# Two-layer mixer network with product-key expert lookup and final norm

A Trainium2 kernel in raw Bass, and a series of changes to it. Each change is traced through the code, then its result is given.

SP loads the constants, the 256 tokens and, per layer, `cols`, `rows`, `keysT` and 19 weight blocks through the eight slots of `wring`. In each of two layers the engines normalise, project and mix the tokens, add the result to `h`, normalise again, and score `NKEY` keys for each half-query of eight heads. For each head and token block VectorE's `top` picks 16 expert ids, GpSimd gathers their rows into `uring` and `vring`, `use` forms dots against the normalised tokens in PSUM banks 0 to 3, and TensorE accumulates weighted `vring` rows into banks 4 to 7. Semaphores wrapped in `Signal` order the engines: a wait's threshold is `layer * per_layer + k + start`, so increments per layer must equal `per_layer`. Drains stand between dependent instructions of one engine.

## The inputs

The reference program's inputs, by name, type and shape:

~~~text
x: float32 [1, 256, 1024]
norm1_g: float32 [2, 1024]
w_in: float32 [2, 1024, 2824]
gdn_conv_w: float32 [2, 4, 768]
gdn_a_log: float32 [2, 4]
gdn_dt_bias: float32 [2, 4]
gdn_norm_g: float32 [2, 64]
s5_lambda_re: float32 [2, 16, 64]
s5_lambda_im: float32 [2, 16, 64]
s5_b_re: float32 [2, 16, 64, 16]
s5_b_im: float32 [2, 16, 64, 16]
s5_c_re: float32 [2, 16, 16, 64]
s5_c_im: float32 [2, 16, 16, 64]
s5_d: float32 [2, 256]
s5_log_step: float32 [2, 16]
s5_glu_w: float32 [2, 256, 512]
s5_glu_b: float32 [2, 512]
diff_lq1: float32 [2, 64]
diff_lk1: float32 [2, 64]
diff_lq2: float32 [2, 64]
diff_lk2: float32 [2, 64]
diff_norm_g: float32 [2, 128]
w_out: float32 [2, 1024, 1024]
norm2_g: float32 [2, 1024]
peer_wq: float32 [2, 1024, 1024]
peer_keys: float32 [2, 8, 2, 128, 64]
peer_u: float32 [2, 16384, 1024]
peer_v: float32 [2, 16384, 1024]
final_g: float32 [1024]
~~~

## The kernel

This version passes the check below. Parts that the changes do not touch are left out, as marked.

~~~python
from contextlib import ExitStack
import numpy as np
import concourse.bass as bass
from concourse import mybir
P = 128
D = 1024
KT = D // P
SEQ = 256
TB = SEQ // P
DEPTH = 2
HEADS = 4
DK = 64
CONV = 4
QKV = 3 * HEADS * DK
CT = QKV // P
GROUPS, GCH, NSTATE = 16, 16, 64
ROUNDS = 3
MT = GROUPS * NSTATE // P
DV2 = 128
PH = 8
NKEY = 128
TOPK = 16
NEXP = NKEY * NKEY
EPS = 1e-6
BLK = 256
NEG = -1.0e30
LOWEST = -3.0e38
F32 = mybir.dt.float32
U32 = mybir.dt.uint32
ALU = mybir.AluOpType
ACT = mybir.ActivationFunctionType
AX = mybir.AxisListType.X
IN_COLS = {"u": 1032, "qkv0": 0, "qkv1": 256, "qkv2": 512, "z": 768,
           "v0": 2312, "v1": 2568, "q0": 1288, "q1": 1544, "k0": 1800, "k1": 2056}
BLOCKS = list(IN_COLS) + [f"out{i}" for i in range(4)] + [f"wq{i}" for i in range(4)]
NB = len(BLOCKS)
RING = 8
FIRST_SLOT = RING - NB % RING
def slot(n):
    return (n + FIRST_SLOT) % RING
FILLS = ["u", "qkv0", "qkv1", "qkv2", "ab", "z", "v0", "v1", "q0", "q1", "k0", "k1"]
def fields(*pairs):
    at, out = 0, {}
    for name, n in pairs:
        out[name] = (at, at + n)
        at += n
    return out, at
COLS, NCOLS = fields(("g1", KT), ("conv", CT * CONV), ("lre", MT), ("lim", MT), ("lst", MT), ("dsk", 2),
                     ("wab", KT * 8), ("bre", 2 * P), ("bim", 2 * P), ("cre", MT * 32), ("cim", MT * 32),
                     ("glu", 2 * 512))
ROWS, NROWS = fields(("alog", HEADS), ("dt", HEADS), ("gng", DK), ("lq1", 64), ("lk1", 64), ("lq2", 64),
                     ("lk2", 64), ("dng", DV2), ("glb", 512), ("g2", D), ("laminit", 1), ("lamrest", 1),
                     ("expoff", 1), ("pad", 1))
LEVELS = 7
CST, NCST = fields(("ident", P), ("tri", P), ("negT", P), ("negq", P), ("lev", LEVELS * P), ("iota", TOPK))
class Signal:
    def __init__(self, sem, per_layer, start=0):
        self.sem, self.per_layer, self.start = sem, per_layer, start
    def __call__(self, layer, k):
        return self.sem, layer * self.per_layer + (k + self.start)
def build(nc, x, w_blocks, cols_d, rows_d, keys_d, u_tab, v_tab, cst_d, fin_d, out):
    with ExitStack() as ctx:
        _build(nc, ctx, x, w_blocks, cols_d, rows_d, keys_d, u_tab, v_tab, cst_d, fin_d, out)
def _build(nc, ctx, x, w_blocks, cols_d, rows_d, keys_d, u_tab, v_tab, cst_d, fin_d, out):
    def sb(name, shape, dt=F32):
        return ctx.enter_context(nc.sbuf_tensor(name, shape, dt))
    def signal(name, per_layer, start=0):
        return Signal(ctx.enter_context(nc.semaphore(name)), per_layer, start)
# ... lines 69 to 77 left out
    big = sb("big", [P, 2 * 16 * 1024])
    def col(name):
        return cols[:, COLS[name][0]:COLS[name][1]]
    def row(name):
        return rows[:, ROWS[name][0]:ROWS[name][1]]
    def const(name):
        return cst[:, CST[name][0]:CST[name][1]]
# ... lines 85 to 91 left out
    def scratch(n):
        a = taken[0]
        taken[0] += n
        assert taken[0] <= 32768, taken[0]
        return big[:, a:a + n]
# ... lines 97 to 138 left out
    def tiny(n, dt=F32):
        a = sm[0]
        sm[0] += n
        assert sm[0] <= 1024
        return small[:, a:a + n] if dt == F32 else small[:, a:a + n].bitcast(dt)
# ... lines 144 to 172 left out
    MX = (0, 8, 12, 16)
    ps = ctx.enter_context(nc.psum_tensor("ps", [P, 8, 512], F32))
    def bank(i):
        return ps[:, i, :]
# ... lines 177 to 250 left out
    pd_ready = signal("pd_ready", ROUNDS)
    pT_done = signal("pT_done", ROUNDS)
    pT_ready = signal("pT_ready", ROUNDS)
    ao_done = signal("ao_done", TB)
    ao_inv = signal("ao_inv", 1)
    ao_root = signal("ao_root", 1)
    mix_ready = signal("mix_ready", 1)
    proj_done = signal("proj_done", 4)
    resid = signal("resid", 4)
    pq_done = signal("pq_done", 5)
    pq_ready = signal("pq_ready", 5)
    sc_done = signal("sc_done", 5)
    sc_ready = signal("sc_ready", 1 + PH)
    xy_ready = signal("xy_ready", 2)
    y_init = signal("y_init", 1)
    NG = PH * TB
    params_free = signal("params_free", 1, start=1)
    ids_ready = signal("ids_ready", NG)
    top_ready = signal("top_ready", NG)
    gexp_ready = signal("gexp_ready", NG)
    dot_done = signal("dot_done", NG * TOPK, start=TOPK)
    gelu_arg = signal("gelu_arg", NG)
    gelu_tanh = signal("gelu_tanh", NG)
    p_ready = signal("p_ready", NG)
    diag_ready = signal("diag_ready", NG * TOPK)
    v_used = signal("v_used", NG * TOPK, start=TOPK)
    pool_gate = signal("pool_gate", 0)
    final_ss = signal("final_ss", 0)
    final_inv = signal("final_inv", 0)
# ... lines 280 to 282 left out
    def nat_tanh(j):
        return nat[:, :, :].rearrange("p b c -> p (b c)")[:, j * SEQ:(j + 1) * SEQ]
    @block.sync
    def _(sp):
        sp.dma_start(cst[:, :], cst_d).then_inc(cst_in.sem, 16)
        sp.dma_start(h[:, :, :], x.rearrange("o (b p) d -> p (o b) d", p=P)).then_inc(x_in.sem, 16)
        with sp.Fori(0, DEPTH) as layer:
            sp.wait_ge(*params_free(layer, 0))
            sp.dma_start(cols[:, :], cols_d[bass.ds(layer, 1), :, :].rearrange("o p c -> p (o c)")).then_inc(params_in.sem, 16)
            sp.dma_start(rows[:, :], rows_d[bass.ds(layer, 1), :, :].rearrange("o p c -> p (o c)")).then_inc(params_in.sem, 16)
            sp.dma_start(keysT[:, :, :].rearrange("p h n -> p (h n)"),
                         keys_d[bass.ds(layer, 1), :, :].rearrange("o p c -> p (o c)")).then_inc(params_in.sem, 16)
            for n in range(NB):
                if n == 0:
                    sp.wait_ge(*dot_done(layer, 0))
                elif n >= RING:
                    sp.wait_ge(*w_used(layer, n - RING + 1))
                sp.dma_start(wring[:, slot(n), :, :].rearrange("p k c -> p (k c)"),
                             w_blocks[bass.ds(layer * NB + n, 1), :, :].rearrange("o p c -> p (o c)")
                             ).then_inc(w_in[slot(n)].sem, 16)
        sp.wait_ge(*params_free(DEPTH, 0))
        sp.dma_start(row("g2"), fin_d).then_inc(fin_in.sem, 16)
        sp.wait_ge(final_ready.sem, 1)
        sp.dma_start(out.rearrange("o (b p) d -> p (o b) d", p=P), hn[:, :, :]).then_inc(out_done.sem, 16)
        sp.wait_ge(out_done.sem, 16)
    @block.tensor
    def _(pe):
        def mm(o, a, b, start=True, stop=True):
            return nc.tensor.matmul(o, a, b, start=start, stop=stop, skip_group_check=True)
        def turn(o, a):
            return nc.tensor.transpose(o, a, ident)
        def turn_block(src, t):
            for b in range(2):
                for k in range(4):
                    ins = turn(bank(2 * t + b)[:, k * P:(k + 1) * P], src[:, t, (4 * b + k) * P:(4 * b + k + 1) * P])
                ins.then_inc(tr_done.sem, 1)
        def turn_tokens(src, banks):
            for b in range(4):
                for k in range(2):
                    for t in range(TB):
                        ins = turn(bank(banks[b])[:, (2 * k + t) * P:(2 * k + t + 1) * P],
                                   src[:, t, (2 * b + k) * P:(2 * b + k + 1) * P])
                ins.then_inc(tr_done.sem, 1)
        def block_in(layer, n):
            pe.wait_ge(*w_in[slot(n)](layer, 16 * (n // RING + 1)))
        def fill_wait(layer, f):
            prev = f - 4
            if prev >= 0:
                pe.wait_ge(*fill_act(layer, prev + 1))
# ... lines 332 to 356 left out
        def bu(layer, m):
            if m >= 3:
                pe.wait_ge(*bu_used(layer, m - 2))
            r = slice(32 * (m % 4), 32 * (m % 4) + 32)
            for i, name in enumerate(("bre", "bim")):
                ins = mm(bank(m % 3)[:, 256 * i:256 * i + 256],
                         col(name).rearrange("p (c n) -> p c n", c=2)[r, m // 4, :], uT[r, m // 4, :])
            ins.then_inc(bu_done.sem, 1)
        def y_part(layer, m):
            pe.wait_ge(*state_ready(layer, m + 1))
            if m == 0:
                pe.wait_ge(*cz_ready(layer, 1))
            for i, cz in enumerate((cz_re, cz_im)):
                ins = mm(bank(3)[:, 256 * (m // 4):256 * (m // 4) + 256], cz[:, m, :], s5st[:, m % 2, i, :],
                         m % 4 == 0 and i == 0, m % 4 == 3 and i == 1)
            ins.then_inc(y_acc.sem, 1)
# ... lines 373 to 375 left out
        with pe.Fori(0, DEPTH) as layer:
            pe.wait_ge(*hn_ready(layer, 1))
            turn_tokens(hn, (4, 5, 6, 7))
            pe.wait_ge(*params_in(layer, 48))
            pe.wait_ge(*trT_ready(layer, 4))
            fill(layer, 0)
            pe.wait_ge(*fill_act(layer, 1))
# ... lines 383 to 406 left out
            def glu(t):
                for k in range(2):
                    ins = mm(bank(3 + 4 * t), s5w[:, k, t * P:(t + 1) * P],
                             col("glu").rearrange("p (k n) -> p k n", k=2)[:, k, :], k == 0, k == 1)
                ins.then_inc(glu_done.sem, 1)
# ... lines 412 to 454 left out
            def att_turn(r):
                pe.wait_ge(*pd_ready(layer, r + 1))
                if r == 0:
                    pe.wait_ge(*att_max(layer, ROUNDS))
                elif r == 2:
                    pe.wait_ge(*pT_ready(layer, 1))
                for i in range(4):
                    src = (prob0[:, i, 0, :] if r == 0 else
                           prob1[:, 2 * (r - 1) + i // 2, 0, (i % 2) * P:(i % 2 + 1) * P])
                    ins = turn(bank(7 if r == 1 else 3)[:, i * P:(i + 1) * P], src)
                ins.then_inc(pT_done.sem, 1)
            def att_values(t):
                pe.wait_ge(*pT_ready(layer, 2 if t == 0 else 3))
                for hd in range(HEADS):
                    for kb_ in range(t + 1):
                        lhs = pT0[:, hd // 2, hd % 2, :] if t == 0 else pT1[:, hd, kb_, :]
                        ins = mm(bank(7 if t == 0 else 3)[:, hd * P:(hd + 1) * P], lhs,
                                 vbuf[:, kb_, hd * P:(hd + 1) * P], kb_ == 0, kb_ == t)
                ins.then_inc(ao_done.sem, 1)
# ... lines 474 to 491 left out
            def solve(c, rhs):
                for hd in range(HEADS):
                    ins = mm(bank(4 * c)[:, hd * DK:(hd + 1) * DK], TIT[c][:, hd, :], rhs[:, hd * DK:(hd + 1) * DK])
                ins.then_inc(vnew_done.sem, 1)
            def inside(c):
                for hd in range(HEADS):
                    ins = mm(bank(4 * c + 2)[:, hd * DK:(hd + 1) * DK], QK[c][:, hd, :],
                             unew[:, c, hd * DK:(hd + 1) * DK])
                ins.then_inc(gout_done.sem, 1)
# ... lines 501 to 520 left out
            def project(t, half):
                for i in (2 * half, 2 * half + 1):
                    n = BLOCKS.index(f"out{i}")
                    if t == 0:
                        block_in(layer, n)
                    for k in range(KT):
                        ins = mm(bank(4 + 2 * t + half)[:, 256 * (i % 2):256 * (i % 2) + 256],
                                 hnT[:, k, t * P:(t + 1) * P], wring[:, slot(n), k, :], k == 0, k == KT - 1)
                ins.then_inc(proj_done.sem, 1)
            pe.wait_ge(*mix_ready(layer, 1))
            for t in range(TB):
                turn_block(hn, t)
            pe.wait_ge(*trT_ready(layer, 6))
            project(0, 0)
            project(0, 1)
            pe.wait_ge(*trT_ready(layer, 8))
            project(1, 0)
            pe.wait_ge(*hn_ready(layer, 2))
            turn_block(hn, 0)
            pe.wait_ge(*trT_ready(layer, 10))
            n = BLOCKS.index("wq0")
            block_in(layer, n)
# ... lines 543 to 546 left out
            for a in range(2):
                r = slice(64 * a, 64 * a + 64)
                ins = mm(bank(4 + a)[:, 0:NKEY], diag[r, 0, :], keysT[r, 0, :])
            ins.then_inc(sc_done.sem, 1)
            project(1, 1)
            pe.wait_ge(*proj_done(layer, 4))
            pe.sem_inc(w_used.sem, 4)
            pe.wait_ge(*hn_ready(layer, 3))
            turn_block(hn, 1)
            pe.wait_ge(*trT_ready(layer, 12))
            pe.wait_ge(*sc_ready(layer, 1))
            for i in range(4):
                n = BLOCKS.index(f"wq{i}")
# ... lines 560 to 569 left out
                if i >= 1:
                    pe.wait_ge(*sc_ready(layer, 1 + 2 * i))
                for j in range(2):
                    for t in range(TB):
                        for a in range(2):
                            r = slice(64 * a, 64 * a + 64)
                            ins = mm(bank(6 + a)[:, (2 * t + j) * P:(2 * t + j + 1) * P],
                                     qpT[r, 2 * i + j, t * P:(t + 1) * P], keysT[r, 2 * i + j, :])
                ins.then_inc(sc_done.sem, 1)
            pe.wait_ge(*sc_ready(layer, 1 + PH))
            pe.sem_inc(params_free.sem, 1)
            for t in range(TB):
                for j in range(2):
                    ins = mm(bank(4 + 2 * t + j), ident, h[:, t, 512 * j:512 * j + 512])
            ins.then_inc(y_init.sem, 1)
            with pe.Fori(0, PH) as head:
                for t in range(TB):
                    for k in range(TOPK):
                        n = head * (TB * TOPK) + (t * TOPK + k)
                        pe.wait_ge(*v_in[k](layer, (head * TB + t) * 16 + 16))
                        pe.wait_ge(*diag_ready(layer, n + 1))
                        for j in range(2):
                            ins = mm(bank(4 + 2 * t + j), diag[:, k % 4, :], vring[:, k, 512 * j:512 * j + 512],
                                     False, True)
                        ins.then_inc(v_used.sem, 1)
    @block.vector
    def _(dve):
        V = nc.vector
        fence = V.drain
        def norm_tokens(layer, which, c):
            dve.wait_ge(*ss_ready(layer, which))
            V.tensor_scalar(rstd[:, c], ss[:, c], 1.0 / D, EPS, ALU.mult, ALU.add)
            fence()
            V.reciprocal(rstd[:, c], rstd[:, c]).then_inc(inv_ready.sem, 1)
            dve.wait_ge(*rstd_ready(layer, which))
        def bc(a, shape):
            return a.broadcast_to(shape)
        def conv(layer, j):
            dve.wait_ge(*fill_act(layer, 2 + j // 2))
            V.tensor_scalar(convd[:, j, :], raw[:, j, 0:SEQ], convh[:, 4 * j:4 * j + 1], None, ALU.mult)
            for w in range(1, CONV):
                fence()
                ins = V.scalar_tensor_tensor(convd[:, j, :], raw[:, j, w:w + SEQ], convh[:, 4 * j + w:4 * j + w + 1],
                                             convd[:, j, :], ALU.mult, ALU.add)
            ins.then_inc(conv_done.sem, 1)
        def silu(layer, j):
            dve.wait_ge(*conv_tanh(layer, j + 1))
            V.scalar_tensor_tensor(convd[:, j, :], nat_tanh(j), 1.0, convd[:, j, :], ALU.add,
                                   ALU.mult).then_inc(silu_ready.sem, 1)
        dve.wait_ge(cst_in.sem, 16)
        dve.wait_ge(x_in.sem, 16)
        dve.sem_inc(h_ready.sem, 1)
        dve.sem_inc(dot_done.sem, TOPK)
        with dve.Fori(0, DEPTH) as layer:
            norm_tokens(layer, 1, slice(0, TB))
            for t in range(TB):
                ins = V.tensor_scalar(hn[:, t, :], h[:, t, :], rstd[:, t:t + 1], None, ALU.mult)
            ins.then_inc(hn_ready.sem, 1)
            V.memset(raw[:, :, 0:3], 0.0).then_inc(pads_ready.sem, 1)
            dve.wait_ge(*params_in(layer, 48))
            V.tensor_scalar(convh, col("conv"), 0.5, None, ALU.mult)
            dve.wait_ge(*step_ready(layer, 1))
            V.tensor_tensor(xr, col("lre"), stp, ALU.mult)
            V.tensor_tensor(th, col("lim"), stp, ALU.mult)
            fence()
            V.tensor_scalar(xr, xr, -80.0, 80.0, ALU.max, ALU.min)
# ... lines 636 to 664 left out
            V.scalar_tensor_tensor(cosm1, s2, -2.0, s2, ALU.mult, ALU.mult)
            V.tensor_tensor(t2, col("lre"), col("lre"), ALU.mult)
            V.tensor_tensor(t1, col("lim"), col("lim"), ALU.mult)
            fence()
# ... lines 669 to 692 left out
            while n < SEQ:
                pc, psn = pw[0] if n in (1, 4, 16, 64) else pw[1]
                nc_, ns_ = pw[1] if n in (1, 4, 16, 64) else pw[0]
                A = s5a.rearrange("p (m t) -> p m t", m=MT)[:, :, 0:n]
                B = s5b.rearrange("p (m t) -> p m t", m=MT)[:, :, 0:n]
# ... lines 698 to 728 left out
            for m in range(MT):
                dve.wait_ge(*bu_done(layer, m + 1))
                o = bank(m % 3).rearrange("p (r t) -> p r t", r=2)
                A = s5a[:, 0:512].rearrange("p (r t) -> p r t", r=2)
                B = s5b[:, 0:512].rearrange("p (r t) -> p r t", r=2)
                R = s5a[:, 512:1024].rearrange("p (r t) -> p r t", r=2)
                S = s5b[:, 512:1024].rearrange("p (r t) -> p r t", r=2)
# ... lines 736 to 816 left out
            dve.wait_ge(*glu_done(layer, 1))
            V.tensor_tensor(s5a[:, 0:512], bank(3), row("glb"), ALU.add).then_inc(glu_pre.sem, 1)
            dve.wait_ge(*z_tanh(layer, 1))
            V.scalar_tensor_tensor(glu_t, glu_t, 1.0, zbuf, ALU.add, ALU.mult)
# ... lines 821 to 839 left out
            def glu_second():
                dve.wait_ge(*glu_done(layer, 2))
                V.tensor_tensor(s5b[:, 0:512], bank(7), row("glb"), ALU.add).then_inc(glu_pre.sem, 1)
            def glu_out():
                for t in range(TB):
                    s = s5a if t == 0 else s5b
                    dve.wait_ge(*glu_tanh(layer, t + 1))
                    V.tensor_scalar(s[:, 256:512], s[:, 256:512], 0.5, 0.5, ALU.mult, ALU.add)
                    fence()
                    V.tensor_tensor(hn[:, t, 256:512], s[:, 0:256], s[:, 256:512], ALU.mult)
                fence()
            def probs_of(r):
                return prob0 if r == 0 else prob1[:, 2 * r - 2:2 * r]
# ... lines 853 to 953 left out
            dve.wait_ge(*ao_root(layer, 1))
            V.tensor_scalar(dss, dss, row("lamrest"), None, ALU.mult)
            fence()
            for t in range(TB):
                for hd in range(HEADS):
                    a = ao[:, t, hd * P:(hd + 1) * P]
                    V.scalar_tensor_tensor(a, a, dss[:, 4 * t + hd:4 * t + hd + 1], row("dng"), ALU.mult, ALU.mult)
            dve.wait_ge(*go_root(layer, 1))
            for t in range(TB):
                o4 = og[:, t, :].rearrange("p (h d) -> p h d", h=HEADS)
                V.tensor_tensor(o4, o4, bc(gss[:, t, :][:, :, None], [P, HEADS, DK]), ALU.mult)
                fence()
                V.tensor_tensor(o4, o4, bc(row("gng")[:, None, :], [P, HEADS, DK]), ALU.mult)
            fence()
            V.tensor_tensor(hn[:, :, 0:256], og, glu_t, ALU.mult)
            V.drain().then_inc(mix_ready.sem, 1)
            def second_norm(t):
                for half in range(2):
                    dve.wait_ge(*proj_done(layer, 2 * t + half + 1))
                    hh = h[:, t, 512 * half:512 * half + 512]
                    V.tensor_tensor(hh, hh, bank(4 + 2 * t + half), ALU.add).then_inc(resid.sem, 1)
                norm_tokens(layer, 2 + t, slice(t, t + 1))
                dve.wait_ge(*trT_ready(layer, 8))
                V.scalar_tensor_tensor(hn[:, t, :], h[:, t, :], rstd[:, t:t + 1], row("g2"), ALU.mult,
                                       ALU.mult).then_inc(hn_ready.sem, 1)
            second_norm(0)
            def top(layer, head, t, lead=False):
                dve.wait_ge(*sc_ready(layer, 1 if lead else head + 2))
                if lead:
                    V.tensor_copy(expoff, row("expoff"))
                else:
                    V.tensor_copy(scur, scores[:, t, bass.ds(head, 1), :].rearrange("p o (a n) -> p (o a) n", a=2))
                fence()
                for a in range(2):
                    V.max(sv[:, a, 0:8], scur[:, a, :])
                fence()
                for a in range(2):
                    V.max_index(si[:, a, 0:8], sv[:, a, 0:8], scur[:, a, :])
                    V.match_replace(scur2[:, a, :], sv[:, a, 0:8], scur[:, a, :], LOWEST)
                fence()
                for a in range(2):
                    V.max(sv[:, a, 8:16], scur2[:, a, :])
                fence()
                for a in range(2):
                    V.max_index(si[:, a, 8:16], sv[:, a, 8:16], scur2[:, a, :])
                c2d = cand.rearrange("p (a b) -> p a b", a=TOPK)
                V.tensor_tensor(c2d, bc(sv[:, 0, :][:, :, None], [P, TOPK, TOPK]),
                                bc(sv[:, 1, :][:, None, :], [P, TOPK, TOPK]), ALU.add)
                fence()
                V.tensor_copy(sif, si)
                V.max(tv[:, 0:8], cand)
                fence()
                V.max_index(tp[:, 0:8], tv[:, 0:8], cand)
                V.match_replace(cand2, tv[:, 0:8], cand, LOWEST)
                fence()
                V.max(tv[:, 8:16], cand2)
                fence()
                V.max_index(tp[:, 8:16], tv[:, 8:16], cand2)
                V.tensor_scalar(gate[:, t, :], tv, tv[:, 0:1], None, ALU.subtract).then_inc(top_ready.sem, 1)
                fence()
                V.tensor_scalar(ab_u[:, 0, :], tp, 4, None, ALU.logical_shift_right)
                V.tensor_scalar(ab_u[:, 1, :], tp, 15, None, ALU.bitwise_and)
                fence()
                V.tensor_copy(ab_f, ab_u)
                fence()
                V.tensor_tensor(onehot.rearrange("p a k n -> p (a k) n"),
                                bc(ab_f.rearrange("p a k -> p (a k)")[:, :, None], [P, 2 * TOPK, TOPK]),
                                bc(iota[:, None, :], [P, 2 * TOPK, TOPK]), ALU.is_equal)
                fence()
                for a in range(2):
                    V.tensor_tensor(onehot[:, a, :, :], onehot[:, a, :, :],
                                    bc(sif[:, a, :][:, None, :], [P, TOPK, TOPK]), ALU.mult)
                fence()
                V.tensor_reduce(eij.rearrange("p a k -> p (a k)"), onehot.rearrange("p a k n -> p (a k) n"), AX, ALU.add)
                fence()
                V.scalar_tensor_tensor(eij[:, 0, :], eij[:, 0, :], float(NKEY), eij[:, 1, :], ALU.mult, ALU.add)
                fence()
                if not lead:
                    dve.wait_ge(*v_used(layer, (head * TB + t - 1) * TOPK))
                V.tensor_scalar(ids[:, t, :], eij[:, 0, :], expoff, None, ALU.add).then_inc(ids_ready.sem, 1)
            def use(layer, head, t, following):
                n = head * TB + t
                xt = ps[:, 2 * t:2 * t + 2, :].rearrange("p b n -> p (b n)")
                for k in range(TOPK):
                    if k == TOPK // 2 and following is not None:
                        following()
                    dve.wait_ge(*u_in[k](layer, n * 16 + 16))
                    V.tensor_tensor_reduce(uring[:, k, :], uring[:, k, :], xt, 1.0, 0.0, ALU.mult, ALU.add,
                                           dots[:, t, k:k + 1]).then_inc(dot_done.sem, 1)
                fence()
                dt_ = dots[:, t, :]
                V.tensor_tensor(ge[:, 0, :], dt_, dt_, ALU.mult)
                fence()
                V.tensor_scalar(ge[:, 0, :], ge[:, 0, :], 0.044715, 1.0, ALU.mult, ALU.add)
                fence()
                V.tensor_tensor(gt[:, t, :], ge[:, 0, :], dt_, ALU.mult).then_inc(gelu_arg.sem, 1)
                dve.wait_ge(*gexp_ready(layer, n + 1))
                V.reciprocal(nmax[:, t:t + 1], gz[:, t:t + 1])
                fence()
                V.tensor_scalar(dt_, dt_, nmax[:, t:t + 1], 0.5, ALU.mult, ALU.mult)
                fence()
                V.tensor_tensor(dt_, dt_, gate[:, t, :], ALU.mult)
                fence()
                dve.wait_ge(*gelu_tanh(layer, n + 1))
                V.scalar_tensor_tensor(pk[:, t, :], gt[:, t, :], 1.0, dt_, ALU.add, ALU.mult).then_inc(p_ready.sem, 1)
            top(layer, 0, 0, lead=True)
            second_norm(1)
            dve.wait_ge(*xy_ready(layer, TB))
            with dve.Fori(0, PH - 1) as head:
                use(layer, head, 0, lambda: top(layer, head, 1))
                use(layer, head, 1, lambda: top(layer, head + 1, 0))
            use(layer, PH - 1, 0, lambda: top(layer, PH - 1, 1))
            use(layer, PH - 1, 1, None)
            dve.wait_ge(*v_used(layer, NG * TOPK))
            for t in range(TB):
                ins = V.tensor_copy(h[:, t, :], ps[:, 4 + 2 * t:6 + 2 * t, :].rearrange("p b n -> p (b n)"))
            V.drain().then_inc(h_ready.sem, 1)
        dve.wait_ge(final_ss.sem, 1)
        V.tensor_scalar(rstd, ss, 1.0 / D, EPS, ALU.mult, ALU.add)
        fence()
        V.reciprocal(rstd, rstd).then_inc(final_inv.sem, 1)
        dve.wait_ge(final_root.sem, 1)
        dve.wait_ge(fin_in.sem, 16)
        for t in range(TB):
            V.scalar_tensor_tensor(hn[:, t, :], h[:, t, :], rstd[:, t:t + 1], row("g2"), ALU.mult, ALU.mult)
        V.drain().then_inc(final_ready.sem, 1)
    @block.scalar
    def _(act):
        S = nc.scalar
        fence = S.drain
        def squares(sig):
            for t in range(TB):
                S.activation(hn[:, t, :], h[:, t, :], ACT.Square, accum_out=ss[:, t:t + 1])
            S.drain().then_inc(sig.sem, 1)
        act.wait_ge(cst_in.sem, 16)
        act.wait_ge(x_in.sem, 16)
        with act.Fori(0, DEPTH) as layer:
            act.wait_ge(*h_ready(layer, 0))
            squares(ss_ready)
            act.wait_ge(*inv_ready(layer, 1))
            S.activation(rstd, rstd, ACT.Sqrt).then_inc(rstd_ready.sem, 1)
            act.wait_ge(*params_in(layer, 48))
            S.activation(stp, col("lst"), ACT.Exp).then_inc(step_ready.sem, 1)
            act.wait_ge(*half_angle(layer, 1))
            S.activation(s2, s2, ACT.Sin)
            S.activation(c2, c2, ACT.Sin)
            S.drain().then_inc(sines_ready.sem, 1)
            for b in range(4):
                act.wait_ge(*tr_done(layer, b + 1))
                for k in range(2):
                    S.activation(hnT[:, 2 * b + k, :], bank(4 + b)[:, 256 * k:256 * k + 256], ACT.Copy,
                                 scale=col("g1")[:, 2 * b + k:2 * b + k + 1])
                S.drain().then_inc(trT_ready.sem, 1)
            act.wait_ge(*pads_ready(layer, 1))
            dests = {f"qkv{i}": raw[:, 2 * i:2 * i + 2, 3:3 + SEQ] for i in range(3)}
            dests |= {"u": uT, "z": zbuf, "v0": vbuf[:, :, 0:256], "v1": vbuf[:, :, 256:512],
                     "q0": qT[:, 0:2, :], "q1": qT[:, 2:4, :], "k0": kT[:, 0:2, :], "k1": kT[:, 2:4, :]}
            for f, name in enumerate(FILLS):
                act.wait_ge(*fill_done(layer, f + 1))
                o = bank(4 + f % 4)
                if name == "ab":
                    S.activation(ab, o[:, 0:16].rearrange("p (b c) -> p b c", b=TB), ACT.Copy).then_inc(fill_act.sem, 1)
                else:
                    S.activation(dests[name], o.rearrange("p (b c) -> p b c", b=2), ACT.Copy).then_inc(fill_act.sem, 1)
                j = f - 5
                if 0 <= j < CT:
                    act.wait_ge(*conv_done(layer, j + 1))
                    S.activation(nat_tanh(j), convd[:, j, :], ACT.Tanh).then_inc(conv_tanh.sem, 1)
                if f == 10:
                    act.wait_ge(*a_pre(layer, 1))
                    S.activation(beta, ab[:, :, 4:8], ACT.Tanh, scale=0.5)
                    S.activation(gb_, gb_, ACT.Exp, scale=-1.0)
                    S.activation(ea, row("alog"), ACT.Exp)
                    fence()
                    S.activation(gb_, gb_, ACT.Ln, bias=1.0)
                    S.drain().then_inc(a_ln.sem, 1)
            act.wait_ge(*y_arg(layer, 1))
            S.activation(s5w, s5w, ACT.Tanh, scale=float(np.sqrt(2.0 / np.pi))).then_inc(y_tanh.sem, 1)
            S.activation(glu_t, zbuf, ACT.Tanh, scale=0.5)
            S.activation(zbuf, zbuf, ACT.Copy, scale=0.5)
            S.drain().then_inc(z_tanh.sem, 1)
            for c in range(TB):
                act.wait_ge(*nat_done(layer, c + 1))
                S.activation(nat[:, c, 0:512], bank(4 + 2 * c), ACT.Copy)
                S.activation(nat[:, c, 512:768], bank(5 + 2 * c)[:, 0:256], ACT.Copy)
                S.drain().then_inc(nat_ready.sem, 1)
            for c in range(TB):
# ... lines 1141 to 1153 left out
            def glu_gates():
                for t in range(TB):
                    s = s5a if t == 0 else s5b
                    act.wait_ge(*glu_pre(layer, t + 1))
                    S.activation(s[:, 256:512], s[:, 256:512], ACT.Tanh, scale=0.5).then_inc(glu_tanh.sem, 1)
            def att_exps(r):
                prob = (prob0 if r == 0 else prob1[:, 2 * r - 2:2 * r]).rearrange("p h m k -> p (h m) k")
                act.wait_ge(*att_max(layer, r + 1))
                for i in range(MX[r + 1] - MX[r]):
                    at = MX[r] + i
                    S.activation(prob[:, i, :], prob[:, i, :], ACT.Exp, bias=mx[:, at:at + 1],
                                 scale=DK ** -0.5, accum_out=zsum[:, at:at + 1])
                S.drain().then_inc(att_exp.sem, 1)
            def att_copy(r):
                act.wait_ge(*pT_done(layer, r + 1))
                if r == 0:
                    S.activation(pT0, bank(3).rearrange("p (b g q) -> p b g q", b=2, g=2), ACT.Copy).then_inc(pT_ready.sem, 1)
                else:
                    S.activation(pT1.rearrange("p h c q -> p (h c q)")[:, 512 * (r - 1):512 * r],
                                 bank(7 if r == 1 else 3), ACT.Copy).then_inc(pT_ready.sem, 1)
            between = {1: [glu_gates], 2: [lambda: att_exps(0)], 3: [lambda: att_exps(1)],
                       4: [lambda: att_exps(2)], 5: [lambda: att_copy(0)], 6: [lambda: att_copy(1), lambda: att_copy(2)]}
            for lv in range(1, LEVELS):
                for c in range(TB):
                    act.wait_ge(*x_done(layer, TB * (lv - 1) + c + 1))
                    S.activation(XM[c], bank(4 * c).rearrange("p (h i) -> p h i", h=HEADS), ACT.Copy).then_inc(x_ready.sem, 1)
                for step in between[lv]:
                    step()
            for c in range(TB):
                act.wait_ge(*vnew_done(layer, c + 1))
                S.activation(unew[:, c, :], bank(4 * c)[:, 0:256], ACT.Copy).then_inc(vnew_ready.sem, 1)
            act.wait_ge(*ao_inv(layer, 1))
            S.activation(dss, dss, ACT.Sqrt).then_inc(ao_root.sem, 1)
            act.wait_ge(*go_inv(layer, 1))
            S.activation(gss, gss, ACT.Sqrt).then_inc(go_root.sem, 1)
            def copy_block(turn_no, t):
                for b in range(2):
                    act.wait_ge(*tr_done(layer, 4 * turn_no + 2 * t + b + 1))
                    S.activation(hnT[:, 4 * b:4 * b + 4, t * P:(t + 1) * P],
                                 bank(2 * t + b).rearrange("p (k t) -> p k t", k=4), ACT.Copy)
                    S.drain().then_inc(trT_ready.sem, 1)
            def second_norm(t):
                act.wait_ge(*resid(layer, 2 * t + 2))
                S.activation(hn[:, t, :], h[:, t, :], ACT.Square, accum_out=ss[:, t:t + 1])
                S.drain().then_inc(ss_ready.sem, 1)
                act.wait_ge(*inv_ready(layer, 2 + t))
                S.activation(rstd[:, t:t + 1], rstd[:, t:t + 1], ACT.Sqrt).then_inc(rstd_ready.sem, 1)
                copy_block(2, t)
                for j in range(2):
                    S.activation(bank(2 * t + j), hn[:, t, 512 * j:512 * j + 512], ACT.Copy)
                S.drain().then_inc(xy_ready.sem, 1)
            for t in range(TB):
                copy_block(1, t)
            second_norm(0)
            act.wait_ge(*pq_done(layer, 1))
            S.activation(diag[:, 0, :], bank(4)[:, 0:P], ACT.Copy).then_inc(pq_ready.sem, 1)
            act.wait_ge(*sc_done(layer, 1))
            for a in range(2):
                S.activation(scur[:, a, :], bank(4 + a)[:, 0:NKEY], ACT.Copy)
            S.drain().then_inc(sc_ready.sem, 1)
            second_norm(1)
            for i in range(4):
                act.wait_ge(*pq_done(layer, i + 2))
                S.activation(qpT[:, 2 * i:2 * i + 2, :], bank(4 + i % 2).rearrange("p (b t) -> p b t", b=2), ACT.Copy).then_inc(pq_ready.sem, 1)
                act.wait_ge(*sc_done(layer, i + 2))
                for a in range(2):
                    S.activation(scores[:, :, 2 * i:2 * i + 2, a * NKEY:(a + 1) * NKEY],
                                 bank(6 + a).rearrange("p (t h n) -> p t h n", t=TB, h=2), ACT.Copy)
                S.drain().then_inc(sc_ready.sem, 2)
            def softmax(layer, head, t):
                n = head * TB + t
                act.wait_ge(*top_ready(layer, n + 1))
                S.activation(gate[:, t, :], gate[:, t, :], ACT.Exp, accum_out=gz[:, t:t + 1])
                S.drain().then_inc(gexp_ready.sem, 1)
            def gates(layer, head, t):
                n = head * TB + t
                act.wait_ge(*gelu_arg(layer, n + 1))
                S.activation(gt[:, t, :], gt[:, t, :], ACT.Tanh, scale=float(np.sqrt(2.0 / np.pi))).then_inc(gelu_tanh.sem, 1)
                act.wait_ge(*p_ready(layer, n + 1))
                for k in range(TOPK):
                    act.wait_ge(*v_used(layer, n * TOPK + (k - 3)))
                    S.activation(diag[:, k % 4, :], ident, ACT.Copy, scale=pk[:, t, k:k + 1]).then_inc(diag_ready.sem, 1)
            with act.Fori(0, PH) as head:
                for t in range(TB):
                    softmax(layer, head, t)
                    gates(layer, head, t)
        act.wait_ge(*h_ready(DEPTH, 0))
        squares(final_ss)
        act.wait_ge(final_inv.sem, 1)
        S.activation(rstd, rstd, ACT.Sqrt).then_inc(final_root.sem, 1)
    @block.gpsimd
    def _(pool):
        def gather(dst, table, index, done):
            nc.gpsimd.indirect_dma_start(dst, None, table, bass.IndirectOffsetOnAxis(ap=index, axis=0)
                                         ).then_inc(done.sem, 16)
        with pool.Fori(0, DEPTH) as layer:
            with pool.Fori(0, PH) as head:
                for t in range(TB):
                    n = head * TB + t
                    pool.wait_ge(*ids_ready(layer, n + 1))
                    pool.sem_inc(pool_gate.sem, 1)
                    pool.wait_ge(*w_used(layer, NB - 4))
                    pool.sem_inc(pool_gate.sem, 1)
                    for k0 in (0, TOPK // 2):
                        for k in range(k0, k0 + TOPK // 2):
                            pool.wait_ge(*dot_done(layer, (n - 1) * TOPK + (k + 1)))
                            pool.sem_inc(pool_gate.sem, 1)
                            if k >= TOPK // 2 and k % 2 == 0:
                                pool.wait_ge(*w_used(layer, NB - (TOPK - k) // 2 + 1))
                                pool.sem_inc(pool_gate.sem, 1)
                            gather(uring[:, k, :], u_tab, ids[:, t, k:k + 1], u_in[k])
                        for k in range(k0, k0 + TOPK // 2):
                            pool.wait_ge(*v_used(layer, (n - 1) * TOPK + (k + 1)))
                            pool.sem_inc(pool_gate.sem, 1)
                            if k == TOPK - 2:
                                pool.wait_ge(*y_init(layer, 1))
                                pool.sem_inc(pool_gate.sem, 1)
                            gather(vring[:, k, :], v_tab, ids[:, t, k:k + 1], v_in[k])
def kernel(**inputs):
    import concourse.bacc as bacc
    from concourse.bass_utils import run_bass_kernel_spmd
    a = {k: np.asarray(v) for k, v in inputs.items()}
    L = DEPTH
    def tiles(w):
        return w.reshape(L, KT, P, -1).transpose(0, 2, 1, 3)
    w_in, w_out, w_q = tiles(a["w_in"]), tiles(a["w_out"]), tiles(a["peer_wq"])
    blocks = [w_in[..., c:c + BLK] for c in IN_COLS.values()]
    blocks += [w[..., i * BLK:(i + 1) * BLK] for w in (w_out, w_q) for i in range(4)]
    w_blocks = np.stack(blocks, 1).reshape(L * NB, P, KT * BLK)
    def states(v):
        return v.reshape(L, MT, P).transpose(0, 2, 1)
    cols = np.zeros((L, P, NCOLS), np.float32)
    def put(arr, where, name, value):
        lo, hi = where[name]
        arr[:, :, lo:hi] = value.reshape(L, -1, hi - lo)
    put(cols, COLS, "g1", a["norm1_g"].reshape(L, KT, P).transpose(0, 2, 1))
    put(cols, COLS, "conv", a["gdn_conv_w"].reshape(L, CONV, CT, P).transpose(0, 3, 2, 1))
    put(cols, COLS, "lre", states(a["s5_lambda_re"]))
# ... lines 1292 to 1323 left out
    for name, value in (("ident", i == j), ("tri", j <= i), ("negT", np.where(j <= i, 0.0, NEG)),
                        ("negq", np.where(i <= j, 0.0, NEG)), ("lev", np.concatenate(levels, 1)),
                        ("iota", np.tile(np.arange(TOPK), (P, 1)))):
# ... lines 1327 to 1334 left out
    args = [nc.dram_tensor(k, v.shape, F32, kind="ExternalInput").ap() for k, v in named.items()]
    args.append(nc.dram_tensor("out_0", (1, SEQ, D), F32, kind="ExternalOutput").ap())
# ... lines 1337 to 1340 left out
~~~

## The check

Each version is built for the chip and then run in the instruction-level simulator with its race detector on. The run must end, and the outputs must be finite and agree with the reference within bounds. A version can fail by a data race (a PSUM bank conflict among them), a semaphore race, a deadlock, NaN or inf, wrong values, a read of memory that it has not written, or a refusal by the build. The simulator fills memory that was never written with NaN and refuses most reads of bytes that still belong to an earlier tile.

## Change 1, to the kernel above

~~~diff
--- before.py
+++ after.py
@@ -260,7 +260,7 @@
     pq_done = signal("pq_done", 5)
     pq_ready = signal("pq_ready", 5)
     sc_done = signal("sc_done", 5)
-    sc_ready = signal("sc_ready", 1 + PH)
+    sc_ready = signal("sc_ready", 5)
     xy_ready = signal("xy_ready", 2)
     y_init = signal("y_init", 1)
     NG = PH * TB
@@ -978,12 +978,9 @@
                                        ALU.mult).then_inc(hn_ready.sem, 1)
             second_norm(0)
             def top(layer, head, t, lead=False):
-                dve.wait_ge(*sc_ready(layer, 1 if lead else head + 2))
-                if lead:
-                    V.tensor_copy(expoff, row("expoff"))
-                else:
+                if not lead:
                     V.tensor_copy(scur, scores[:, t, bass.ds(head, 1), :].rearrange("p o (a n) -> p (o a) n", a=2))
-                fence()
+                    fence()
                 for a in range(2):
                     V.max(sv[:, a, 0:8], scur[:, a, :])
                 fence()
@@ -1056,9 +1053,11 @@
                 fence()
                 dve.wait_ge(*gelu_tanh(layer, n + 1))
                 V.scalar_tensor_tensor(pk[:, t, :], gt[:, t, :], 1.0, dt_, ALU.add, ALU.mult).then_inc(p_ready.sem, 1)
+            dve.wait_ge(*sc_ready(layer, 1))
             top(layer, 0, 0, lead=True)
             second_norm(1)
-            dve.wait_ge(*xy_ready(layer, TB))
+            dve.wait_ge(*xy_ready(layer, 1))
+            V.sem_inc(params_free.sem, 1)
             with dve.Fori(0, PH - 1) as head:
                 use(layer, head, 0, lambda: top(layer, head, 1))
                 use(layer, head, 1, lambda: top(layer, head + 1, 0))
@@ -1085,6 +1084,17 @@
             for t in range(TB):
                 S.activation(hn[:, t, :], h[:, t, :], ACT.Square, accum_out=ss[:, t:t + 1])
             S.drain().then_inc(sig.sem, 1)
+        def copy_turned(layer, turn_no, banks, gain):
+            for b in range(4):
+                act.wait_ge(*tr_done(layer, 4 * turn_no + b + 1))
+                for k in range(2):
+                    src = bank(banks[b])[:, 256 * k:256 * k + 256]
+                    dst = hnT[:, 2 * b + k, :]
+                    if gain:
+                        S.activation(dst, src, ACT.Copy, scale=col("g1")[:, 2 * b + k:2 * b + k + 1])
+                    else:
+                        S.activation(dst, src, ACT.Copy)
+                S.drain().then_inc(trT_ready.sem, 1)
         act.wait_ge(cst_in.sem, 16)
         act.wait_ge(x_in.sem, 16)
         with act.Fori(0, DEPTH) as layer:
@@ -1098,12 +1108,7 @@
             S.activation(s2, s2, ACT.Sin)
             S.activation(c2, c2, ACT.Sin)
             S.drain().then_inc(sines_ready.sem, 1)
-            for b in range(4):
-                act.wait_ge(*tr_done(layer, b + 1))
-                for k in range(2):
-                    S.activation(hnT[:, 2 * b + k, :], bank(4 + b)[:, 256 * k:256 * k + 256], ACT.Copy,
-                                 scale=col("g1")[:, 2 * b + k:2 * b + k + 1])
-                S.drain().then_inc(trT_ready.sem, 1)
+            copy_turned(layer, 0, (4, 5, 6, 7), True)
             act.wait_ge(*pads_ready(layer, 1))
             dests = {f"qkv{i}": raw[:, 2 * i:2 * i + 2, 3:3 + SEQ] for i in range(3)}
             dests |= {"u": uT, "z": zbuf, "v0": vbuf[:, :, 0:256], "v1": vbuf[:, :, 256:512],
~~~

The change declares `sc_ready` at 5 per layer, reworks the `sc_ready`, `xy_ready` and `expoff` lines around `top`, adds a VectorE increment of `params_free`, and moves a ScalarE copy loop into `copy_turned`. Two things are to be checked: whether `expoff` holds the layer's offset when `top` forms `ids`, and whether the `sc_ready` and `params_free` waits match the increments made per layer.

In the kernel above the lead `top` runs `V.tensor_copy(expoff, row("expoff"))`, and its last line, `V.tensor_scalar(ids[:, t, :], eij[:, 0, :], expoff, None, ALU.add)`, reads `expoff` on VectorE. The diff deletes that copy and adds no other write of `expoff`. `top(layer, 0, 0, lead=True)` is layer 0's first call. It finds `scur` written by ScalarE and writes `sv`, `si`, `tv` and `eij` itself, so it runs as far as the `ids` line. There it reads bytes that were never written. On a chip, stale bytes would shift the row numbers.

ScalarE raises `sc_ready` by 1 after the `scur` copies and by 2 in each of four passes, 9 per layer. Declared at 5, layer 1's first threshold is 6, already passed by layer 0's 9. The first of the other `top` calls in each layer reads `scores` with no wait for the passes that write it, and `V.sem_inc(params_free.sem, 1)` adds a second credit per layer.

These faults come later. In layer 0 the declared 5 is multiplied by zero, and on VectorE the lead `top` precedes both that increment and every other `top`.

Verdict: it reads memory that it has not written, or goes out of bounds.

Result: the version read memory that it had not written, or went out of bounds.

~~~text
RuntimeError: Attempt to read data for sbuf tensor small (id: 14) accessed memory that's uninitialized
~~~

## Change 2, to the kernel above

~~~diff
--- before.py
+++ after.py
@@ -1058,7 +1058,6 @@
                 V.scalar_tensor_tensor(pk[:, t, :], gt[:, t, :], 1.0, dt_, ALU.add, ALU.mult).then_inc(p_ready.sem, 1)
             top(layer, 0, 0, lead=True)
             second_norm(1)
-            dve.wait_ge(*xy_ready(layer, TB))
             with dve.Fori(0, PH - 1) as head:
                 use(layer, head, 0, lambda: top(layer, head, 1))
                 use(layer, head, 1, lambda: top(layer, head + 1, 0))
~~~

The change removes VectorE's wait for `xy_ready(layer, TB)` ahead of the loop of `use` calls. Two things are to be checked: whether ScalarE's copies of `hn` into banks 0 and 1 are ordered before the first dot of `use(layer, head, 0, ...)`, and whether its copies into banks 2 and 3 are ordered, through the `sc_ready` wait in `top`, before `use(layer, head, 1, ...)` reads them.

ScalarE's `second_norm(0)` copies `hn[:, 0, :]` into `bank(0)` and `bank(1)` and drains. Only afterwards does it copy `scur` and run `S.drain().then_inc(sc_ready.sem, 1)`, the first step of the 9 by which `sc_ready` rises per layer. By the Trainium skill's page "PSUM — Partial Sum Buffer", ScalarE's queue is strict FIFO and a drain waits for the engine to go idle. The lead `top` on VectorE waits for `sc_ready(layer, 1)`, which is `9 * layer + 1`. Banks 0 and 1 are therefore complete before the first dot.

`second_norm(1)` writes banks 2 and 3 and drains before ScalarE's loop over `i`. That loop's first increment takes `sc_ready` from `9 * layer + 1` to `9 * layer + 3`. At `k == TOPK // 2` of `use(layer, 0, 0, ...)`, VectorE calls `top(layer, 0, 1)`, which waits for `9 * layer + 2`. Only the increment after the bank copies can meet that, and `t = 1` is read later.

The eight dots ahead of that call read banks 0 and 1, while TensorE and ScalarE work on banks 2 to 7. No bank is shared, and each dot writes only `dots` and a `uring` slot already filled by a gather that does not wait for `xy_ready`, so nothing depended on the removed wait.

Verdict: it passes the check.

Result: the version passed the check.

## Change 3, to the kernel above

This one passes the check and is taken as given; a later change starts from it.

~~~diff
--- before.py
+++ after.py
@@ -1033,6 +1033,7 @@
                 V.tensor_scalar(ids[:, t, :], eij[:, 0, :], expoff, None, ALU.add).then_inc(ids_ready.sem, 1)
             def use(layer, head, t, following):
                 n = head * TB + t
+                dve.wait_ge(*xy_ready(layer, t + 1))
                 xt = ps[:, 2 * t:2 * t + 2, :].rearrange("p b n -> p (b n)")
                 for k in range(TOPK):
                     if k == TOPK // 2 and following is not None:
@@ -1246,29 +1247,39 @@
         def gather(dst, table, index, done):
             nc.gpsimd.indirect_dma_start(dst, None, table, bass.IndirectOffsetOnAxis(ap=index, axis=0)
                                          ).then_inc(done.sem, 16)
+        def u_rows(layer, n, t, slots, first=False):
+            for k in slots:
+                pool.wait_ge(*dot_done(layer, (n - 1) * TOPK + (k + 1)))
+                pool.sem_inc(pool_gate.sem, 1)
+                if first and k >= TOPK // 2 and k % 2 == 0:
+                    pool.wait_ge(*w_used(layer, NB - (TOPK - k) // 2 + 1))
+                    pool.sem_inc(pool_gate.sem, 1)
+                gather(uring[:, k, :], u_tab, ids[:, t, k:k + 1], u_in[k])
+        def v_rows(layer, n, t, slots):
+            for k in slots:
+                pool.wait_ge(*v_used(layer, (n - 1) * TOPK + (k + 1)))
+                pool.sem_inc(pool_gate.sem, 1)
+                gather(vring[:, k, :], v_tab, ids[:, t, k:k + 1], v_in[k])
+        def group(layer, n, t):
+            pool.wait_ge(*ids_ready(layer, n + 1))
+            pool.sem_inc(pool_gate.sem, 1)
+            u_rows(layer, n, t, range(TOPK))
+            v_rows(layer, n, t, range(TOPK))
         with pool.Fori(0, DEPTH) as layer:
-            with pool.Fori(0, PH) as head:
-                for t in range(TB):
-                    n = head * TB + t
-                    pool.wait_ge(*ids_ready(layer, n + 1))
-                    pool.sem_inc(pool_gate.sem, 1)
-                    pool.wait_ge(*w_used(layer, NB - 4))
-                    pool.sem_inc(pool_gate.sem, 1)
-                    for k0 in (0, TOPK // 2):
-                        for k in range(k0, k0 + TOPK // 2):
-                            pool.wait_ge(*dot_done(layer, (n - 1) * TOPK + (k + 1)))
-                            pool.sem_inc(pool_gate.sem, 1)
-                            if k >= TOPK // 2 and k % 2 == 0:
-                                pool.wait_ge(*w_used(layer, NB - (TOPK - k) // 2 + 1))
-                                pool.sem_inc(pool_gate.sem, 1)
-                            gather(uring[:, k, :], u_tab, ids[:, t, k:k + 1], u_in[k])
-                        for k in range(k0, k0 + TOPK // 2):
-                            pool.wait_ge(*v_used(layer, (n - 1) * TOPK + (k + 1)))
-                            pool.sem_inc(pool_gate.sem, 1)
-                            if k == TOPK - 2:
-                                pool.wait_ge(*y_init(layer, 1))
-                                pool.sem_inc(pool_gate.sem, 1)
-                            gather(vring[:, k, :], v_tab, ids[:, t, k:k + 1], v_in[k])
+            pool.wait_ge(*ids_ready(layer, 1))
+            pool.sem_inc(pool_gate.sem, 1)
+            pool.wait_ge(*w_used(layer, NB - 4))
+            pool.sem_inc(pool_gate.sem, 1)
+            u_rows(layer, 0, 0, range(TOPK // 2))
+            v_rows(layer, 0, 0, range(TOPK - 2))
+            u_rows(layer, 0, 0, range(TOPK // 2, TOPK), first=True)
+            pool.wait_ge(*sc_done(layer, 5))
+            pool.sem_inc(pool_gate.sem, 1)
+            v_rows(layer, 0, 0, range(TOPK - 2, TOPK))
+            with pool.Fori(0, PH - 1) as head:
+                for t in (1, 0):
+                    group(layer, head * TB + (2 - t), t)
+            group(layer, NG - 1, 1)
 def kernel(**inputs):
     import concourse.bacc as bacc
     from concourse.bass_utils import run_bass_kernel_spmd
~~~

## Change 4, on top of change 3

~~~diff
--- before.py
+++ after.py
@@ -1059,7 +1059,6 @@
                 V.scalar_tensor_tensor(pk[:, t, :], gt[:, t, :], 1.0, dt_, ALU.add, ALU.mult).then_inc(p_ready.sem, 1)
             top(layer, 0, 0, lead=True)
             second_norm(1)
-            dve.wait_ge(*xy_ready(layer, TB))
             with dve.Fori(0, PH - 1) as head:
                 use(layer, head, 0, lambda: top(layer, head, 1))
                 use(layer, head, 1, lambda: top(layer, head + 1, 0))
~~~

The change removes the single `xy_ready(layer, TB)` wait before the head loop and leaves the wait inside `use`. Two things are to be checked: whether `xy_ready(layer, t + 1)` in `use` orders ScalarE's writes of banks `2 * t` and `2 * t + 1` before the dots read them, and whether what `use` writes for the first group is free while ScalarE may still be in `second_norm(1)`.

ScalarE's `second_norm(t)` writes `bank(2 * t + j)` for `j` in 0 and 1, then runs `S.drain().then_inc(xy_ready.sem, 1)`, first for `t = 0`, then for `t = 1`. That is 2 per layer, as declared. In `use` the threshold is `2 * layer + 1` for `t = 0`, met once banks 0 and 1 are written, and `2 * layer + 2` for `t = 1`, met once banks 2 and 3 are. `xt` covers `2 * t:2 * t + 2`, so every dot follows the writes of its own pair.

Before its first dot VectorE has passed `rstd_ready(layer, 3)` in its own `second_norm(1)`. ScalarE then has only `copy_block(2, 1)` and two copies left there, touching `hnT`, `hn[:, 1, :]` and banks 2 and 3. VectorE's first eight dots read banks 0 and 1 and write `uring` and `dots`. Each waits for `u_in[k]`, and those gathers follow `ids_ready(layer, 1)`, raised before VectorE's `second_norm(1)`, so before this change too they could write `uring` in that window.

At `k == 8`, `top` waits for `sc_ready(layer, 2)`, which ScalarE raises after `second_norm(1)`. The remaining writes follow it.

Verdict: it passes the check.

Result: the version passed the check.

## Change 5, on top of change 4

~~~diff
--- before.py
+++ after.py
@@ -1033,7 +1033,6 @@
                 V.tensor_scalar(ids[:, t, :], eij[:, 0, :], expoff, None, ALU.add).then_inc(ids_ready.sem, 1)
             def use(layer, head, t, following):
                 n = head * TB + t
-                dve.wait_ge(*xy_ready(layer, t + 1))
                 xt = ps[:, 2 * t:2 * t + 2, :].rearrange("p b n -> p (b n)")
                 for k in range(TOPK):
                     if k == TOPK // 2 and following is not None:
~~~

The change removes the `xy_ready(layer, t + 1)` wait from `use`, which leaves VectorE no wait on `xy_ready`. Two things are to be checked: whether the `sc_ready` wait in the `top` called halfway through `use(layer, 0, 0, ...)` orders ScalarE's writes of banks 2 and 3 before `t = 1` reads them, and whether earlier VectorE waits order the writes of banks 0 and 1 before `t = 0`.

`use(layer, 0, 0, ...)` calls `top(layer, 0, 1)` at `k == 8`, and that waits for `sc_ready(layer, 0 + 2)`: 2 in layer 0 and 11 in layer 1. ScalarE raises `sc_ready` by 1 after the `scur` copies, to 1 or 10. The next step, by 2 to 3 or 12, ends pass `i = 0`. Between the two stands `second_norm(1)`, which writes banks 2 and 3 and drains. The wait can pass only on the second step, so both banks are written before `t = 1` starts.

Banks 0 and 1 are written by `second_norm(0)`, which drains before ScalarE copies `scur`. The lead `top` waits for `sc_ready(layer, 1)`, 1 or 10, raised by the drain after those copies. On ScalarE's FIFO queue that drain follows the bank writes, and VectorE passes the wait before its first dot of `t = 0`.

While those first eight dots read banks 0 and 1, `turn_block(hn, 1)` and ScalarE's `second_norm(1)` use banks 2 and 3, and inside the head loop TensorE writes only `bank(4 + 2 * t + j)`. Both token blocks stay ordered.

Verdict: it passes the check.

Result: the version passed the check.
